# A change to a kernel

A Trainium2 kernel in raw Bass. Each change is traced through the code before it is run; then its result is given, and at the end why.

## The inputs

From the reference program:

~~~python
D_MODEL = 1024
BATCH = 1
SEQ = 512
DEPTH = 1
POOL_WINDOWS = (2, 4, 8, 16)
N_POOL_GROUPS = len(POOL_WINDOWS)
POOL_GROUP_DIM = D_MODEL // 8
POOL_WIDTH = N_POOL_GROUPS * POOL_GROUP_DIM
SSD_WIDTH = D_MODEL
SSD_HEAD_DIM = 64
SSD_HEADS = SSD_WIDTH // SSD_HEAD_DIM
SSD_GROUPS = 2
HEADS_PER_GROUP = SSD_HEADS // SSD_GROUPS
SSD_STATE = 128
SSD_CONV = 4
SSD_CHUNK = 128
CONV_DIM = SSD_WIDTH + 2 * SSD_GROUPS * SSD_STATE
MIX_WIDTH = POOL_WIDTH + SSD_WIDTH
IN_PROJ_DIM = POOL_WIDTH + SSD_WIDTH + CONV_DIM + SSD_HEADS
PEER_HEADS = 8
PEER_TOPK = 16
N_KEYS = 128
N_EXPERTS = N_KEYS * N_KEYS
D_KEY = 256
PEER_BLOCK = 128
N_MOD = 6
EPS = 1e-6
N_META = 16
CHUNK = 64
N_PAD = CHUNK - N_META
GLA_HEADS = 4
GLA_DK = 128
GLA_DV = 256
GLA_KEY = GLA_HEADS * GLA_DK
GLA_VAL = GLA_HEADS * GLA_DV
GATE_RANK = 16
GATE_TAU = 16.0
SSM_WIDTH = D_MODEL
SSM_GROUP = 16
SSM_GROUPS = SSM_WIDTH // SSM_GROUP
SSM_STATE = 64
D_FF = 4 * D_MODEL
Q_END = GLA_KEY
def setup_inputs(seed=0):
    out = dict(first_inputs(seed))
    for name, value in second_inputs(seed + 1).items():
        if name != "x":
            out[name + "_2"] = value
    return out
def setup_inputs(seed=0):
    import zlib
    import numpy as np
    out = dict(_drawn_inputs(seed))
    spreads = {}
    factors = {'norm_mix': 4.142,
     'norm_ffn': 4.466,
     'pool_b': 7.705,
     'conv_b': 4.951,
     'ssd_norm': 5.695,
     'a_re_2': 8.0,
     'b_re_2': 3.555,
     'b_im_2': 3.54,
     'c_re_2': 3.595,
     'c_im_2': 3.537,
     'b_glu_2': 4.681}
    for name, (base, spread) in spreads.items():
        noise = np.random.default_rng([zlib.crc32(name.encode()), seed]).standard_normal(out[name].shape)
        drawn = base * np.exp(spread * noise) if base else spread * noise
        out[name] = __import__('jax').numpy.asarray(drawn.astype(out[name].dtype))
    for name, factor in factors.items():
        out[name] = (out[name] * factor).astype(out[name].dtype)
    return out
~~~

## The kernel

This version passes the check below. Parts that the changes do not touch are left out, as marked.

~~~python
import numpy as np
from contextlib import ExitStack, contextmanager
import concourse.bass as bass
from concourse import mybir
F32 = mybir.dt.float32
F32R = mybir.dt.float32r
BF16 = mybir.dt.bfloat16
U32 = mybir.dt.uint32
ALU = mybir.AluOpType
ACT = mybir.ActivationFunctionType
AX = mybir.AxisListType
P = 128
D, T = 1024, 512
# ... lines 14 to 28 left out
NB = T2 // SB
NBM = META // SB
NBT = NB - NBM
GP = P // S5H
# ... lines 33 to 39 stand in the diff
GCHUNK = 32
NGC = TD // GCHUNK
NGATH = 5
SPB = 8
# ... lines 44 to 52 left out
PAR = {}
# ... lines 54 to 60 left out
TWO_PI = 2.0 * np.pi
MAGIC = 12582912.0
C1 = 6.28125
C2 = float(np.float32(TWO_PI - 6.28125))
PI_IN = 3.1415925
STAGES = {
    "in": (24, 8, 1, T), "out": (8, 12, 1, T), "query": (16, 8, 1, T),
# ... lines 68 to 72 left out
NSLOT, SLOT = 4, 2048
SHARED = {
    "act_events": [("cact", 1), ("sq1", 8), ("rt1", 1), ("h_ready", 8), ("dt_e", 1), ("eacs", 1), ("cdec", 1),
                   ("dte", 1), ("conv_out", 12), ("btok", 2), ("dec_e", 16), ("sq2", 8), ("rt2", 1), ("sq3", 8), ("rt3", 1),
                   ("h2_ready", 8),
# ... lines 78 to 84 stand in the diff
    "act_5": [("o_set", 8), ("s5_y", 8)],
# ... lines 86 to 92 stand in the diff
    "pe_5": [("acol_mm", 1), ("s5_ymm", 8)],
    "dma_1": [("g_stored0", 96), ("T_in", 1024)],
    "dve_events": [("pads", 1), ("xr", 8), ("dt_x", 1), ("a_col", 1), ("conv_acc", 12), ("xdt", 8), ("cbm", 2), ("hst", 6),
                   ("ymix", 8), ("xr2", 8), ("hsplit", 1), ("xf_ready", 8), ("gate_lin", 4), ("gd", 1),
# ... lines 97 to 99 left out
    "dve_1": [("dte_x", 1), ("sc_free", 4), ("ktok", 9)],
    "dve_2": [("xdte", 3), ("mdec", 16), ("gate_x", 1), ("sm", 8)],
    "dve_3": [("yoff", 6), ("sel", 1), ("st", 32)],
    "dve_4": [("ytok", 8), ("b_hot", 96), ("s5_w", 8)],
# ... lines 104 to 120 left out
    def base(self, name):
        return PLACE.get(name, (name, 0))[1]
FREE = "free"
class Turn:
    def __init__(self, eng, sems, own):
        self.eng, self.sems, self.own = eng, sems, own
        self.base, self.k, self.per, self.i = {}, {}, {}, None
# ... lines 128 to 143 left out
    def wait(self, sem, value):
        self.eng.wait_ge(self.sems[sem], self.sems.base(sem) + value)
    @contextmanager
    def loop(self, n, **per):
        with self.eng.Fori(0, n) as i:
# ... lines 149 to 154 left out
def build(nc, io):
    ctx = ExitStack()
    with ctx:
        def sb(name, shape, dt=F32):
            return ctx.enter_context(nc.sbuf_tensor(name, shape, dt))
        S = Sems(nc, ctx)
# ... lines 161 to 173 left out
        RING = 0
        X = NSLOT * SLOT
        XW = KT * T2
        H = X + XW
        R0 = H + XW
        def reg(off, n, parts=P):
            return A[0:parts, off:off + n]
# ... lines 181 to 194 left out
        def bank(b, w=512, parts=P):
            return PS[0:parts, b * 512:b * 512 + w]
# ... lines 197 to 225 left out
        HST = X
        BTOK = X + 3072
        ADA = POOLU
        CACT = YMIX
        HHI, HLO = R0, R0 + KT * TD
        DHI, UHI = HLO + KT * TD, HLO + KT * TD + 2048
        ACTB = UHI + 2048
# ... lines 233 to 238 stand in the diff
        assert OH + 2048 <= ARENA
        IDXD, IDXU, GSP, DOT, WSP = (X + 128 * n for n in range(5))
        I1T, I2T, GT = (X + 640 + TD * n for n in range(3))
        WB = X + 640
        HS = WB + 4 * TD
        PV = HS + 1024
        PUI = PV + 256
        PIF = PUI + 256
# ... lines 247 to 250 left out
        STG = CAND, PV + 1152
        assert STG[1] + 4096 <= R0 and SELX + 4 * 384 <= R0
        GB = 2
        OA, OB = UHI, UHI + GB * 512
        GATH = PV
# ... lines 256 to 258 left out
        YTOKS, XRES = DHI, ACTB
        oh16, tf16, ix16, io16 = (nc.alloc_sbuf_tensor_at(f"look_{n}", [P, w_], BF16, offset=at + 4 * (OH + o_))
                                  for n, w_, o_ in (("oh", 2048, 0), ("tf", 256, 1024), ("ix", 256, 1152), ("io", 128, 1280)))
        draw = lambda r: RING + r * SLOT + 1024
        uraw = lambda r: RING + r * SLOT
        wa = lambda b: WB + 2 * TD * b
        wh = lambda b: WB + 2 * TD * b + TD
        for o_, n_, size_ in ((HHI, 2 * KT * TD, TD), (DHI, 4096, 1024), (WB, 4 * TD, TD)):
# ... lines 267 to 285 left out
        WW, CS, SSB, S2, MSK = (X + n for n in (0, 1024, 2080, 3136, 3664))
        assert MSK + 528 <= X + XW
# ... lines 288 to 293 left out
        LR = S5A + 192 + 576
        LI, LMG = LR + 576, LR + 1152
        T5 = LR + 1728
        ANG = T5 + 1056
        BBP = ANG + 1056
        VT = BBP + 256
        assert VT + 1152 <= UHI + 2048
        TAB = POOLU
        WT, V9A, V9B, WWD, KALL, CSD = (TAB + n for n in (0, 1152, 2304, 3456, 5504, 7552))
        assert CSD + 2 * 1056 <= ARENA
# ... lines 304 to 327 left out
        units, tiles, arr = {}, {}, {}
# ... lines 329 to 358 left out
        def split_products(pe, name, rhs):
            nt, kt, parts, w = STAGES[name]
            with pe.Fori(0, nt // 4) as i:
                for j in range(4):
                    for p in range(parts):
# ... lines 364 to 366 left out
                        if p == 0:
                            pe.wait_ge(S["bank_free"], S.base("bank_free") + i * 4 + (tiles[name] + j + 1))
# ... lines 369 to 385 left out
        def load_stage(sp, name):
# ... lines 387 to 390 left out
            if first:
                for k in range(KT):
                    sp.dma_start(reg(X + k * T, T), io["xT"][k * P:(k + 1) * P, :]).then_inc(S[f"x_in{k}"], 16)
# ... lines 394 to 419 left out
        def far_tile(pe, name, v, src, k0, k1, ready=None):
            nt, kt, parts, w = STAGES[name]
            s = v % NSLOT
            if k0 == 0:
                pe.wait_ge(S[f"w_in{s}"], S.base(f"w_in{s}") + 16 * (arr[name][s] + v // NSLOT + 1))
                pe.wait_ge(S["bank_free"], S.base("bank_free") + tiles[name] + v + 1)
# ... lines 426 to 432 left out
        def stage_products(pe, name, rhs):
            nt, kt, parts, w = STAGES[name]
            cols = [(0, w)] if w <= 512 else [(0, w // 2), (w // 2, w // 2)]
            with pe.Fori(0, nt // 4) as i:
                for j in range(4):
                    for p in range(parts):
# ... lines 439 to 441 left out
                        if p == 0:
                            pe.wait_ge(S["bank_free"], S.base("bank_free") + i * 4 + (tiles[name] + j + 1))
# ... lines 444 to 457 left out
        def ev(tn, name, first):
            tn.base["bank_free"] = 4 + tiles[name] + first
        TAB_W = {"out": {4: 0, 6: 1}, "query": {1: 2, 3: 3, 6: 4, 8: 5, 11: 6, 13: 7}}
        TAB_K = {"out": {5: 0, 7: 1}, "query": {2: 2, 4: 3, 7: 4, 9: 5, 12: 6, 14: 7}}
# ... lines 462 to 487 left out
        def _(sp):
            load_stage(sp, "in")
            load_stage(sp, "out")
            load_stage(sp, "query")
            def load_down(n):
                if n >= NSLOT:
                    sp.wait_ge(S["e_u"], S.base("e_u") + n - 3)
                sp.dma_start(reg(draw(n % NSLOT), 1024), io["down"][n]).then_inc(S[f"down_in{n % NSLOT}"], 16)
# ... lines 496 to 504 left out
            sp.wait_ge(S["unit_done"], S.base("unit_done") + units["query"])
            for n in range(NSLOT):
                load_down(n)
            sp.wait_ge(S["unit_done"], S.base("unit_done") + units["query"] + 16)
            for n in range(NSLOT):
                load_up(n)
            for n in range(NSLOT, EB + NSLOT):
                load_down(n)
# ... lines 513 to 525 stand in the diff
                load_up(NSLOT + q)
                if q % 4 == 3 and q // 4 + 2 < NKEY // 4:
                    load_gates(q // 4 + 2)
                if q == 110:
# ... lines 530 to 551 left out
            sp.wait_ge(S["bank_free"], S.base("bank_free") + 4 + tiles["in2"] + 20)
# ... lines 553 to 602 left out
            sp.dma_start(A[:, X:X + XW].rearrange("p (k t) -> p k t", k=KT)[:, :, META:T2],
                         io["spill"].rearrange("p (k t) -> p k t", k=KT)).then_inc(S["x_back"], 16)
            load_split(sp, ("glu", "out2", "ff1a", "ff2a", "ff1b", "ff2b"))
            for k in range(KT):
                sp.wait_ge(S["h_end"], S.base("h_end") + k + 1)
                sp.dma_start(io["out"][k * P:(k + 1) * P, :], tok1(X + k * T2)).then_inc(S["stored"], 16)
            sp.wait_ge(S["stored"], S.base("stored") + 16 * KT)
        @block.gpsimd
        def _(pool):
# ... lines 612 to 621 left out
            with pool.Fori(1, 6) as i:
# ... lines 623 to 629 left out
            def store_tables(u):
# ... lines 631 to 637 left out
                pool.wait_ge(S["s5_cs"], S.base("s5_cs") + 2 * u + 2)
                pool.dma_start(io["s5cs"][u], reg(CSD + b * 1056, 1056)).then_inc(S[st], 16)
# ... lines 640 to 642 left out
            pool.dma_start(reg(X, KT * T).rearrange("p (k t) -> p k t", k=KT), io["xT"].rearrange("(k p) t -> p k t", p=P))\
# ... lines 644 to 647 left out
            store_tables(0)
            store_tables(1)
            pool.wait_ge(S["h2_ready"], S.base("h2_ready") + 8)
            pool.dma_start(reg(KEYS, 2048), io["keys"]).then_inc(S["keys_in"], 16)
# ... lines 652 to 658 stand in the diff
                pool.wait_ge(S["d_hi"], S.base("d_hi") + n + 1)
                nc.gpsimd.tensor_tensor(rr(draw(n % NSLOT), 1024, "l"), reg(draw(n % NSLOT), 1024),
                                        rr(DHI + (n % 2) * 1024, 1024).bitcast(F32), ALU.subtract)\
                    .then_inc(S["d_loA"], 1)
# ... lines 663 to 676 left out
            pool.dma_start(A[:, X:X + XW].rearrange("p (k t) -> p k t", k=KT)[:, :, 0:META],
# ... lines 678 to 684 left out
            def lows(q, n):
                if n >= NSLOT:
                    with pool.Fori(0, n // NSLOT) as i:
# ... lines 688 to 694 left out
            pool.dma_start(io["spill"].rearrange("p (k t) -> p k t", k=KT),
                           A[:, X:X + XW].rearrange("p (k t) -> p k t", k=KT)[:, :, META:T2]).then_inc(S["x_spilled"], 16)
            lows(4, SPLITS - 4)
        @block.scalar
        def _(act):
# ... lines 700 to 702 left out
            def act_(out, in_, f, sem=None, **kw):
                do(sc.activation(out, in_, f, **kw), sem)
            def norm_root(out, src_bank, sem, scale=1.0 / D):
                act_(out, src_bank, ACT.Sqrt, sem, scale=scale, bias=EPS)
            wait("c_in", 16)
            act_(reg(CACT, D), reg(CACT, D), ACT.Silu, "cact")
            for k in range(KT):
                wait(f"x_in{k}", 16)
                act_(reg(H + k * T, T), reg(X + k * T, T), ACT.Square, "~sq1")
            act_(tick[:, 7:8], reg(CACT, 1), ACT.Sqrt, scale=0.0, bias=1.0)
# ... lines 713 to 716 left out
            def modulated(shift0, sem, done):
                for k in range(KT):
                    wait(sem, k + 1)
                    h = reg(H + k * T, T)
                    act_(h, h, ACT.Identity, "~" + done, scale=gsc[:, k:k + 1], bias=mod[:, shift0 + k:shift0 + k + 1])
            modulated(0, "xr", "h_ready")
            wait("pads", 1)
            def conv_in(m):
                wait("unit_done", m + 1)
                act_(reg(XRAW + m * XRW + 4, T), bank(in_bank(m)), ACT.Copy, "~bank_free")
                wait("bank_free", 4 + m + 1)
                act_(reg(CONV + m * T, T), reg(XRAW + m * XRW + 1, T), ACT.Copy, "~conv_0",
                     scale=par[:, PAR["conv_w"][0] + 4 * m:PAR["conv_w"][0] + 4 * m + 1])
# ... lines 730 to 741 left out
            def decay(h):
                wait("row_mm", h + 1)
# ... lines 744 to 746 left out
                for c in range(NCH):
                    act_(reg(m + c * P, P), bank(h % 2)[:, c * P:(c + 1) * P], ACT.Relu, FREE if c < 3 else None, scale=-1.0,
                         bias=acol[:, c * 16 + h:c * 16 + h + 1])
                act_(reg(m, T), reg(m, T), ACT.Exp, "~dec_e", scale=-1.0)
# ... lines 751 to 753 left out
            act_(dt_t, dtx, ACT.Abs)
            act_(dt_t, dt_t, ACT.Exp, scale=-1.0)
# ... lines 756 to 773 left out
            act_(reg(BTOK, 512), bank(4), ACT.Copy, "~btok")
            act_(reg(BTOK + 512, 512), bank(5), ACT.Copy, "~btok")
# ... lines 776 to 808 left out
            act_(mag8, reg(AR5, 64), ACT.Exp, "s5_e", scale=float(SB))
            act_(reg(SN1, 64), reg(SN1, 64), ACT.Sin, "s5_e")
            act_(reg(CS1, 64), reg(CS1, 64), ACT.Sin, "s5_e")
            wait("s5_x", 2)
            act_(reg(LMG, 576), reg(LMG, 576), ACT.Exp, "s5_e")
            act_(reg(LR, 576), reg(LR, 576), ACT.Sin, "s5_e")
            act_(reg(LI, 576), reg(LI, 576), ACT.Sin, "s5_e")
            def set_W(u):
                if u >= 2:
                    wait(f"s5_st{u % 2}", 64 * (u // 2))
                wait("s5_Wmm", u + 1)
                for h in range(2):
# ... lines 821 to 828 stand in the diff
                    act_(reg(KALL + u % 2 * 1024 + h * 512, 512, S5H), bank(1 + 2 * h, 512, S5H), ACT.Copy, "~s5_K")
            def x1_square(k):
                wait("bank_free", 4 + tiles["out"] + k + 1)
                act_(reg(H + k * T, T), reg(X + k * T, T), ACT.Square, "~sq3")
# ... lines 833 to 842 left out
            x1_square(6)
            x1_square(7)
            act_(tick[:, 7:8], tick[:, 7:8], ACT.Sqrt)
# ... lines 846 to 854 stand in the diff
                if v in TAB_K["query"]:
                    set_K(TAB_K["query"][v])
            for n in range(2):
                wait(f"s5_st{n}", 256)
            def hi_d(n):
                wait(f"down_in{n % NSLOT}", 16 * (n // NSLOT + 1))
                if n >= 2:
                    wait("e_u", n - 1)
                act_(rr(DHI + (n % 2) * 1024, 1024), reg(draw(n % NSLOT), 1024), ACT.Copy, "~d_hi")
            def hi_u(n):
                wait(f"up_in{n % NSLOT}", 16 * (n // NSLOT + 1))
                if n >= 2:
                    wait("e_y", n - 1)
                act_(rr(UHI + (n % 2) * 1024, 1024), reg(uraw(n % NSLOT), 1024), ACT.Copy, "~u_hi")
# ... lines 869 to 884 stand in the diff
                        wait("sc_free", tb + 1)
                gelu(n)
            for n in range(EB):
                if n:
                    hi_d(n + 1)
                gelu_early(n)
            hi_d(EB + 1)
# ... lines 892 to 895 left out
            for n, at_ in enumerate((I1T, I2T, GT)):
                act_(reg(at_, TD), bank(n, TD), ACT.Copy, "~slots_T")
            tn.base["g_evac"] = GB
            for c in range(NGC):
                if c >= 2:
                    wait(f"g_stored{c % 2}", 16 * (c // 2))
                stg = reg(STG[c % 2], GCHUNK * P).rearrange("p (j t) -> p t j", j=P)
                with tn.loop(8 // GB, g_evac=GB) as i:
                    for u_ in range(GB):
# ... lines 905 to 916 stand in the diff
                if EA + q + 1 < NKEY:
                    hi_d(EA + q + 1)
                if q + 1 < NKEY:
                    hi_u(q + 1)
                if EA + q < NKEY:
                    wait("e_w", q + 1)
                    gelu(EA + q)
# ... lines 924 to 928 left out
            for n in range(2 * DT):
                b = n % DT * 2 + n // DT
                act_(reg(YTOKS + (b // 2) * 1024 + (b % 2) * 512, 512), bank(b), ACT.Copy, "~y_set")
            act_(tick[:, 7:8], con("sgn"), ACT.Sqrt, bias=1.0)
            for k in range(KT):
                wait("xf_ready", k + 1)
                act_(reg(SQ5 + k * T, T), reg(YACC + k * T, T), ACT.Square, "~sq5", scale=g_sq[:, k:k + 1])
            wait("meta_in", 16)
            act_(reg(SQM, KT * META).rearrange("p (k t) -> p k t", k=KT),
                 reg(X, XW).rearrange("p (k t) -> p k t", k=KT)[:, :, 0:META], ACT.Square, "~sqm")
            weights_hi(tn, "in2q", None, 0)
            wait("ss5", 1)
            act_(RS[:, META:T2], bank(7), ACT.Sqrt, "~rt5", scale=1.0 / D, bias=EPS * EPS)
            wait("ssm", 1)
            act_(RS[:, 0:META], bank(5, META), ACT.Sqrt, "~rtm", scale=1.0 / D, bias=EPS)
            for k in range(KT):
                act_(reg(SQ4 + k * T, T), reg(YACC + k * T, T), ACT.Square, "~sq4")
            for k in range(KT):
                wait("xn_f", k + 1)
                act_(rr(XH1 + k * T2, T2, "p"), reg(XN + k * T2, T2), ACT.Copy, "~xn_hi")
            act_(rr(WAH, P, "w"), w16[:, P:2 * P], ACT.Copy, "wa_hi")
# ... lines 950 to 953 left out
            for v in range(4):
                wait("unit_done", units["in2q"] + v + 1)
                act_(tok1(PQ + v * T2), bank(2 * v), ACT.Copy, "~bank_free")
                weights_hi(tn, "in2q", None, v + 2)
                if v == 0:
                    wait("alow_mm", 1)
                    for h in range(2):
                        act_(A[0:16, EE + h * 264:EE + (h + 1) * 264], bank(1 + 2 * h, 264, 16), ACT.Copy, "~alow")
            E4, L4 = reg(EE, 4 * T2), reg(LA, 4 * T2)
            wait("gate_lin", 4)
            act_(E4, L4, ACT.Abs)
            act_(E4, E4, ACT.Exp, scale=-1.0)
            act_(E4, E4, ACT.Ln, "ln_e", bias=1.0)
            ev(tn, "in2", 0)
            evacuate(tn, "in2", 0, 4, lambda j, i: act_(
                halves(A[:, bass.ds(i * (4 * T2) + (PK + j * T2), T2)]), pair(j), ACT.Copy, "bank_free"), True)
            wait("gd", 1)
            act_(E4, L4, ACT.Exp, "ge1")
            for m in range(8):
                wait("unit_done", units["in2"] + 4 + m + 1)
                act_(halves(reg(PVV + m * T2, T2)), pair(m % 4), ACT.Copy, "bank_free")
                weights_hi(tn, "in2", None, m + 6)
                if m == 1:
                    wait("gq", 1)
                    act_(E4, L4, ACT.Exp, "ge2", scale=-1.0)
# ... lines 979 to 996 left out
            for s in range(32):
# ... lines 998 to 1005 left out
                if s in GLA_A:
                    c = GLA_A[s]
                    L = GCH[c][1]
                    wait("gla_tr", c + 1)
# ... lines 1010 to 1109 left out
        def _(pe):
            mm = nc.tensor.matmul
# ... lines 1112 to 1125 left out
            def drained(name):
                pe.wait_ge(S["bank_free"], S.base("bank_free") + 4 + tiles[name] + STAGES[name][0])
# ... lines 1128 to 1138 left out
            def ssd_row(h):
# ... lines 1140 to 1144 left out
                last.then_inc(S["row_mm"], 1)
# ... lines 1146 to 1164 left out
            def pool_mix(g):
                pe.wait_ge(S["pooled"], S.base("pooled") + g + 1)
                pe.wait_ge(S["pool_out"], S.base("pool_out") + g)
                mm(bank(7), reg(PWT + g * P, P), reg(YMIX + g * T, T), start=True, stop=True).then_inc(S["pool_mm"], 1)
# ... lines 1169 to 1183 left out
            for v in range(1, 12):
                in_part(pe, v, 0, KT)
                if v == 4:
                    pe.wait_ge(S["a_col"], S.base("a_col") + 1)
                    mm(bank(5)[:, 0:64], causal, a_col, start=True, stop=True)
                    mm(bank(5)[:, 64:128], ones, a_col, start=True, stop=True).then_inc(S["acol_mm"], 1)
# ... lines 1190 to 1290 left out
            def table_K(u):
# ... lines 1292 to 1294 left out
                for g in range(GP):
                    last = mm(bank(1 + g // 4 * 2, 512, 16)[:, (g % 4) * P:(g % 4 + 1) * P],
# ... lines 1297 to 1305 left out
            for v in range(4, 8):
                far_tile(pe, "out", v, YMIX, 0, 12)
                tables_after("out", v)
                if v == 6:
                    for k in range(4):
# ... lines 1311 to 1336 stand in the diff
                    a_, b_ = ((hi, HHI), (hi, HLO), (raw, HHI))[n]
                    w__ = rr(a_ + k * P, P, "l" if a_ == raw else "e")
                    last = mm(bank(b, TD), w__, rr(b_ + k * TD, TD), start=(j == 0), stop=(j == 23))
                if j1 == 24:
                    last.then_inc(S["e_u"], 1)
            def down_unit(raw, hi, b):
                down_part(raw, hi, b, 0, 24)
            def up_unit(b, hi, lo, first=False, final=False):
                for tt_ in range(DT):
                    for n, (w__, x__) in enumerate(((wh(b), hi), (wa(b), hi), (wh(b), lo))):
                        for hf in range(2):
                            last = mm(bank(2 * tt_ + hf), rr(w__ + tt_ * P, P), rr(x__ + hf * 512, 512),
                                      start=(first and n == 0), stop=(final and n == 2))
                last.then_inc(S["e_y"], 1)
            with pe.Fori(0, EB // NSLOT) as i:
                for r in range(NSLOT):
                    pe.wait_ge(S["d_loA"], S.base("d_loA") + i * NSLOT + (r + 1))
                    pe.wait_ge(S["e_g"], S.base("e_g") + i * NSLOT + (r + 1))
                    down_unit(draw(r), DHI + (r % 2) * 1024, 6 + r % 2)
            pe.wait_ge(S["sel"], S.base("sel") + 1)
            for n in range(3):
                for tt_ in range(DT):
# ... lines 1359 to 1377 stand in the diff
                pe.wait_ge(S["e_g"], S.base("e_g") + i * NSLOT + (EA + r + 1))
                down_unit(draw(r), DHI + (r % 2) * 1024, 6 + r % 2)
                pe.wait_ge(S["u_lo"], S.base("u_lo") + i * NSLOT + (r + 1))
# ... lines 1381 to 1384 left out
            with pe.Fori(1, ED // NSLOT) as i:
                for r in range(NSLOT):
                    both(i, r)
            with pe.Fori(0, EA // NSLOT - 1) as i:
# ... lines 1389 to 1405 left out
            for k in range(KT):
                pe.wait_ge(S["sq5"], S.base("sq5") + k + 1)
                last = mm(bank(7), ones, reg(SQ5 + k * T, T), start=(k == 0), stop=(k == 7))
# ... lines 1409 to 1411 left out
            for k in range(KT):
                last = mm(bank(5, META), ones, reg(SQM + k * META, META), start=(k == 0), stop=(k == 7))
            last.then_inc(S["ssm"], 1)
            for k in range(KT):
                pe.wait_ge(S["sq4"], S.base("sq4") + k + 1)
                last = mm(bank(3), ones, reg(SQ4 + k * T, T), start=(k == 0), stop=(k == 7))
# ... lines 1418 to 1420 left out
            def q_tile(v):
                hi, lo = hi_lo(v)
                pe.wait_ge(S["l_lo"], S.base("l_lo") + su["in2q"] + v + 1)
                pe.wait_ge(S["bank_free"], S.base("bank_free") + tiles["in2q"] + v + 1)
                for k in range(KT):
                    if v == 0:
                        pe.wait_ge(S["xn_split"], S.base("xn_split") + k + 1)
                    for n, (w__, x_) in enumerate(((hi, xh1(k)), (hi, xl(k)), (lo, xh1(k)))):
                        last = mm(bank(2 * v), rr(w__ + k * P, P, "l"), x_[:, META:T2], start=(k == 0 and n == 0),
                                  stop=(k == 7 and n == 2))
                last.then_inc(S["unit_done"], 1)
            def gate_heads(m):
                for n in (m, m + 1):
                    b = 5 if n % 2 == 0 else 1
                    for h in range(2):
                        last = mm(bank(b + 2 * h, 264), A[0:16, GUP + n * P:GUP + (n + 1) * P],
# ... lines 1437 to 1441 left out
            for h in range(2):
                for k in range(KT):
                    for n, (w__, x_) in enumerate(((WAH, xh1(k)), (WAH, xl(k)), (WAL, xh1(k)))):
                        last = mm(bank(1 + 2 * h, 264, 16), rr(w__, P, "w")[:, k * 16:(k + 1) * 16],
# ... lines 1446 to 1459 left out
            def half_unit(name, v, hf, rhs):
                hi, lo = hi_lo(v)
                if hf == 0:
                    pe.wait_ge(S["l_lo"], S.base("l_lo") + su[name] + v + 1)
                    pe.wait_ge(S["bank_free"], S.base("bank_free") + tiles[name] + v + 3)
# ... lines 1465 to 1471 left out
            def gla_a(c):
# ... lines 1473 to 1481 left out
                last.then_inc(S["gla_tr"], 1)
# ... lines 1483 to 1555 left out
            for s in range(32):
                name, v = half_stage(s)
                if s == 16:
                    pe.wait_ge(S["o_split"], S.base("o_split") + 1)
                    pe.wait_ge(S["bank_free"], S.base("bank_free") + 4 + tiles["ogla"])
# ... lines 1561 to 1585 left out
            def split_tile(name, t, rhs, ready=None):
                parts = STAGES[name][2]
                for p in range(parts):
# ... lines 1589 to 1593 left out
                    elif p == 0:
                        pe.wait_ge(S["bank_free"], S.base("bank_free") + tiles[name] + t + 1)
# ... lines 1596 to 1634 left out
        def _(dve):
# ... lines 1636 to 1640 left out
            def ts(out, a, s1, s2, op0, op1=None, sem=None):
                do(v.tensor_scalar(out, a, s1, s2, op0, op1) if op1 is not None else
                   v.tensor_scalar(out, a, s1, s2, op0), sem)
# ... lines 1644 to 1648 left out
            v.memset(tick[:, 1:2], 0.0).then_inc(S["g_mm"], GB)
            v.memset(tick[:, 2:3], 0.0).then_inc(S["g_evac"], GB)
            v.memset(tick[:, 3:4], 0.0).then_inc(S["e_g"], 2)
# ... lines 1652 to 1654 left out
            def mod_row(n):
                wait(f"ada_in{n % 8}", 16 * (n // 8 + 1))
                do(v.tensor_tensor_reduce(out=reg(CACT + 1024, D), in0=reg(ADA + (n % 8) * 1024, D), in1=reg(CACT, D),
                                          scale=1.0, scalar=0.0, op0=ALU.mult, op1=ALU.add,
# ... lines 1659 to 1663 left out
            ts(g_sq, g_sq, EPS, None, ALU.add, sem="g_sq")
# ... lines 1665 to 1671 left out
            def scaled_x(sem):
                for k in range(KT):
                    tt(reg(H + k * T, T), reg(X + k * T, T), RS[:, 0:T], ALU.mult, "~" + sem)
# ... lines 1675 to 1824 left out
            def reduced(x, t, n, sem=None):
                ts(t, x, 1.0 / TWO_PI, MAGIC, ALU.mult, ALU.add)
                ts(t, t, MAGIC, None, ALU.subtract)
                stt(x, t, -C1, x, ALU.mult, ALU.add)
                stt(x, t, -C2, x, ALU.mult, ALU.add)
                ts(x, x, -PI_IN, PI_IN, ALU.max, ALU.min, sem)
# ... lines 1831 to 1838 left out
            ts(t0_, t0_, MAGIC, None, ALU.subtract)
            stt(r(TH5), t0_, -C1, r(TH5), ALU.mult, ALU.add)
            stt(r(TH5), t0_, -C2, r(TH5), ALU.mult, ALU.add)
            ts(r(SN1), r(TH5), -PI_IN, PI_IN, ALU.max, ALU.min)
            ts(r(CS1), r(TH5), np.pi / 2, None, ALU.add)
            reduced(r(CS1), t0_, 64)
            ts(r(PH5), r(TH5), float(SB), None, ALU.mult)
            reduced(r(PH5), t0_, 64)
# ... lines 1847 to 1851 left out
            ts(reg(LR, 576), reg(LI, 576), np.pi / 2, None, ALU.add)
            reduced(reg(LI, 576), reg(T5, 576), 576)
            reduced(reg(LR, 576), reg(T5, 576), 576)
            do(v.memset(tick[:, 4:5], 0.0), "s5_x")
            wait("s5_e", 5)
            a1, a2, a3 = reg(T5, 64), reg(T5 + 64, 64), reg(T5 + 128, 64)
            tt(a1, r(MG1), r(CS1), ALU.mult)
            ts(a1, a1, 1.0, None, ALU.subtract)
# ... lines 1860 to 1878 left out
            ts(reg(QB, 1024), reg(QB, 1024), con("sgn"), None, ALU.mult)
            ts(reg(PC, 1024), reg(PC, 1024), con("nsgn"), None, ALU.mult)
            ts(reg(QC, 1024), reg(QC, 1024), -1.0, None, ALU.mult)
# ... lines 1882 to 1903 left out
            def s5_tables(u):
# ... lines 1905 to 1907 left out
                outer(gsh(VT, SB + 1), part(u, LI, 72), part(u, QC, 128), SB + 1)
                tt(reg(v9, 1152), reg(v9, 1152), reg(VT, 1152), ALU.add, "~s5_V9")
                if u:
# ... lines 1911 to 1918 stand in the diff
                x_ = reg(X + n * T, T)
                stt(x_, bank(far_bank(n)), mod[:, 16 + n:17 + n], x_, ALU.mult, ALU.add,
                    "~bank_free" if n < 7 else "bank_free")
# ... lines 1922 to 1939 left out
            def top16(rows, vals, idx, sem):
                def each(f, sem=None):
                    for n, s in enumerate(rows):
                        v0, v1 = reg(vals + n * 16, 8), reg(vals + n * 16 + 8, 8)
                        u0, u1 = (reg(idx + n * 16 + m, 8).bitcast(U32) for m in (0, 8))
                        do(f(s, v0, v1, u0, u1), sem if n == len(rows) - 1 else FREE)
                each(lambda s, v0, v1, u0, u1: v.max(v0, s))
                each(lambda s, v0, v1, u0, u1: v.max_index(u0, v0, s))
                each(lambda s, v0, v1, u0, u1: v.match_replace(s, v0, s, -3.0e38))
                each(lambda s, v0, v1, u0, u1: v.max(v1, s))
                each(lambda s, v0, v1, u0, u1: v.max_index(u1, v1, s), sem)
            wait("h2_ready", 8)
            for k in range(KT):
                do(v.tensor_copy(rr(HHI + k * TD, TD), reg(H + k * T + T0, TD)), FREE if k < KT - 1 else None)
            for k in range(KT):
                tt(rr(HLO + k * TD, TD), reg(H + k * T + T0, TD), rr(HHI + k * TD, TD).bitcast(F32), ALU.subtract,
                   "hsplit" if k == KT - 1 else FREE)
            wait("spilled", 16)
            V4 = reg(PV, 256).rearrange("p (h x k) -> p h x k", h=PH, x=2)
# ... lines 1959 to 1967 stand in the diff
                                 reg(PUI, 256).bitcast(U32).rearrange("p (h x r) -> p h x r", h=PH, x=2)))
                cand = reg(CAND, PH * NCAND).rearrange("p (h x) -> p h x", h=PH)
                tt(cand[:, :, 0:64].rearrange("p h (a b) -> p h a b", a=4),
# ... lines 1971 to 1975 left out
                top16([reg(CAND + h * NCAND, NCAND) for h in range(PH)], TV, TU, None)
# ... lines 1977 to 1986 left out
                ts(bf, af, 4.0, 48.0, ALU.mult, ALU.add)
# ... lines 1988 to 2005 left out
            do(v.tensor_reduce(gsum, g4, AX.X, ALU.add))
# ... lines 2007 to 2009 left out
            stt(reg(TF, 128), i1s, float(NKEY), i2s, ALU.mult, ALU.add, FREE)
            stt(reg(TF + 128, 128), i2s, float(NKEY), i1s, ALU.mult, ALU.add)
# ... lines 2012 to 2014 left out
            with tn.loop(TD // 4 // GB, b_hot=GB) as i:
                for u_ in range(GB):
                    wait("g_mm", i * GB + (u_ + 1))
                    tt(three(OA + u_ * 512, 4, P), bc(con("iota").unsqueeze(1), [P, 4, P]),
                       bc(A[:, bass.ds(i * (4 * GB) + (I1T + 4 * u_), 4)].unsqueeze(2), [P, 4, P]), ALU.is_equal, FREE)
                    for t in range(4):
                        ts(reg(OB + u_ * 512 + t * P, P), con("iota"), A[:, bass.ds(i * (4 * GB) + (I2T + 4 * u_ + t), 1)],
                           A[:, bass.ds(i * (4 * GB) + (GT + 4 * u_ + t), 1)], ALU.is_equal, ALU.mult,
                           "~b_hot" if t == 3 else FREE)
            def low_d(n):
                wait("d_hi", n + 1)
                tt(rr(draw(n % NSLOT), 1024, "l"), reg(draw(n % NSLOT), 1024), rr(DHI + (n % 2) * 1024, 1024).bitcast(F32),
# ... lines 2027 to 2031 left out
            def weigh(n):
# ... lines 2033 to 2037 left out
                wait("e_g", 2 + n + 1)
                a3 = reg(ACTB + n % EA * TD, TD).rearrange("p (c t) -> p c t", c=NGC)
# ... lines 2040 to 2126 left out
            for h in range(GLH):
                wait("gate_mm", h + 1)
                b = 5 if h % 2 == 0 else 1
                ts(reg(LA + h * T2, 264), bank(b, 264), pr("b_gate", h), None, ALU.add, sem=FREE)
# ... lines 2131 to 2146 left out
            scale = float(P) ** -0.5
            wait("bank_free", 4 + tiles["in2"] + 4)
# ... lines 2149 to 2165 left out
            for c, (t0, L) in enumerate(GCH):
                wait("gla_tr", c + 1)
# ... lines 2168 to 2184 left out
            def norm_o(s):
# ... lines 2186 to 2193 left out
                if s in (8, 9):
                    if s == 8:
                        wait("bank_free", 4 + tiles["r"] + 8)
# ... lines 2197 to 2238 left out
            tn.base["bank_free"] = 4 + tiles["ogla"]
# ... lines 2240 to 2258 left out
            for m in range(8):
                wait("bank_free", 4 + tiles["glu"] + 2 * m + 2)
# ... lines 2261 to 2287 left out
            for half in "ab":
                with tn.loop(4, dve_own=8, ff_split=4) as i:
                    for j in range(4):
                        wait("bank_free", i * 4 + (5 + tiles["ff1" + half] + j))
# ... lines 2292 to 2407 left out
~~~

## The check

Each version is built for the chip and then run in the instruction-level simulator with its race detector on. The run must end, and the outputs must be finite and agree with the reference within bounds. A version can fail by a data race, a semaphore race, a deadlock, NaN or inf, wrong values, a read of memory that it has not written, or a refusal by the build. The simulator fills memory that was never written with NaN and refuses most reads of bytes that still belong to an earlier tile.

## Change 1, to the kernel above

~~~diff
--- before.py
+++ after.py
@@ -33,7 +33,7 @@
 T0 = P
 TD = T - T0
 DT = TD // P
-EB, EG = 40, 8
+EB, EG = 44, 4
 EA = EB + EG
 NCAND = 4 * 16 + 12 * 4
 ED = NKEY - EA
@@ -78,7 +78,7 @@
                    ("rt5", 1), ("rt4", 1), ("alow", 2), ("ln_e", 1), ("ge1", 1),
                    ("ge2", 1), ("ge3", 1), ("ge4", 1), ("sq6", 4), ("rt6", 4), ("gs", 8),
                    ("rt7", 1), ("e2_set", 1), ("rt9", 1)],
-    "act_1": [("sc_set", 16)],
+    "act_1": [("sc_set", 12)],
     "act_2": [("gate_e", 1)],
     "act_3": [("slots_T", 3)],
     "act_4": [("vtok", 9), ("s5_S", 8)],
@@ -86,7 +86,7 @@
     "pe_events": [("ss1", 1), ("dt_mm", 1), ("btok_mm", 2), ("cb_mm", 2), ("xs_mm", 8), ("st_mm", 6),
                   ("pool_mm", 4), ("ss2", 1), ("ss3", 1), ("ss5", 1), ("ss4", 1), ("alow_mm", 1), ("gate_mm", 4),
                   ("ss6", 4), ("ss7", 1), ("ss8", 1), ("ss9", 1)],
-    "pe_1": [("row_mm", 16), ("sc_mm", 4), ("gla_tr", 9)],
+    "pe_1": [("row_mm", 16), ("sc_mm", 3), ("gla_tr", 9)],
     "pe_2": [("diag_mm", 16), ("slots_mm", 1), ("gla_sc", 8)],
     "pe_3": [("yoff_mm", 6), ("e_u", 128), ("gla_o", 8), ("s5_Smm", 8)],
     "pe_4": [("yt_mm", 8), ("e_y", 128), ("gla_st", 8), ("s5_Zmm", 16)],
@@ -233,6 +233,8 @@
         QT = ACTB
         KEYS = QT + 16 * T
         SC = KEYS + 2048
+        SC0 = X
+        score = lambda i: SC + i * 2048 if i else SC0
         assert SC + 4 * 2048 == ACTB + EA * TD
         CAND = ACTB + EA * TD
         OH = CAND + 2048
@@ -513,13 +515,12 @@
             for c in range(NGC):
                 sp.wait_ge(S["g_evac"], S.base("g_evac") + GB + 8 * (c + 1))
                 sp.dma_start(io["gates"][c], reg(STG[c % 2], GCHUNK * P)).then_inc(S[f"g_stored{c % 2}"], 16)
-                for n in range(EG):
-                    if 8 * c < 12 * (n + 1) <= 8 * (c + 1):
-                        load_down(EB + NSLOT + n)
             sp.wait_ge(S["g_stored0"], S.base("g_stored0") + 16 * (NGC // 2))
             sp.wait_ge(S["g_stored1"], S.base("g_stored1") + 16 * (NGC // 2))
             load_gates(0)
             load_gates(1)
+            for n in range(EB + NSLOT, EA + NSLOT):
+                load_down(n)
             for q in range(NKEY - NSLOT):
                 if EA + NSLOT + q < NKEY:
                     load_down(EA + NSLOT + q)
@@ -652,7 +653,7 @@
             pool.dma_start(io["spill"], reg(X, KT * T)).then_inc(S["spilled"], 16)
             for u in range(2, 8):
                 store_tables(u)
-            LOOK = {11: 1, 23: 2, 36: 3}
+            LOOK = {8: 1, 20: 2, 32: 3}
             for n in range(EA):
                 if n in LOOK:
                     pool.wait_ge(S["looked"], S.base("looked") + LOOK[n])
@@ -821,8 +822,9 @@
                     act_(reg(WWD + u % 2 * 1024 + h * 512, 512), bank(1 + 2 * h), ACT.Copy, "~s5_W")
             def set_cs(u):
                 wait("s5_ang", u + 1)
-                for h in range(2):
-                    act_(reg(CSD + u % 2 * 1056 + h * 528, 528), reg(ANG + h * 528, 528), ACT.Sin, "~s5_cs")
+                act_(reg(CSD + u % 2 * 1056 + 528, 528), reg(ANG + 528, 528), ACT.Sin, "~s5_cs")
+                act_(reg(ANG, 528), reg(ANG + 528, 528), ACT.Abs)
+                act_(reg(CSD + u % 2 * 1056, 528), reg(ANG, 528), ACT.Sin, "~s5_cs", scale=-1.0, bias=float(np.pi / 2))
             def set_K(u):
                 wait("s5_Kmm", u + 1)
                 for h in range(2):
@@ -846,9 +848,15 @@
             wait("ss3", 1)
             norm_root(RS[:, 0:T], bank(7), "rt3")
             modulated(24, "xr2", "h2_ready")
+            def score_0(g):
+                wait("spilled", 16)
+                wait("s0_mm", g + 1)
+                act_(reg(SC0 + g * 512, 512), bank(5 + 2 * (g % 2)), ACT.Copy, "~s0_set")
             for v in range(16):
                 wait("unit_done", units["query"] + v + 1)
                 act_(reg(QT + v * T, T), bank(far_bank(v)), ACT.Copy, "~bank_free")
+                if v and v % 4 == 0:
+                    score_0(v // 4 - 1)
                 if v in TAB_W["query"]:
                     set_W(TAB_W["query"][v])
                     set_cs(TAB_W["query"][v])
@@ -869,16 +877,16 @@
             def gelu(n):
                 wait("e_u", n + 1)
                 act_(reg(ACTB + n % EA * TD, TD), bank(6 + n % 2, TD), ACT.Gelu, "~e_g")
+            score_0(3)
             hi_d(0)
             hi_d(1)
-            wait("spilled", 16)
             wait("hs_mm", 1)
             for b in range(2):
                 act_(reg(HS + b * 512, 512), bank(4 + b), ACT.Copy, "~hs_set")
-            for tb in range(4):
-                wait("sc_mm", tb + 1)
+            for tb in range(1, 4):
+                wait("sc_mm", tb)
                 for b in range(4):
-                    act_(reg(SC + tb * 2048 + b * 512, 512), bank(4 * (tb % 2) + b), ACT.Copy, "~sc_set")
+                    act_(reg(score(tb) + b * 512, 512), bank(4 * ((tb - 1) % 2) + b), ACT.Copy, "~sc_set")
             def gelu_early(n):
                 for tb in range(4):
                     if (n + 1) * TD > SC - ACTB + 2048 * tb >= n * TD:
@@ -905,12 +913,10 @@
                         wait("g_mm", i * GB + (GB + c * 8 + u_ + 1))
                         act_(stg[:, bass.ds(i * (4 * GB) + 4 * u_, 4), :],
                              bank(u_).rearrange("p (t j) -> p t j", t=4), ACT.Copy, "g_evac")
-                for n in range(EG):
-                    if 8 * c < 12 * (n + 1) <= 8 * (c + 1):
-                        gelu_early(EB + n)
-                        if n < EG - 2:
-                            hi_d(EB + n + 2)
-            hi_d(EA)
+            for n in range(EB, EA):
+                gelu_early(n)
+                if n < EA - 1:
+                    hi_d(n + 2)
             wait("g_mm", GB + TD // 4)
             hi_u(0)
             for q in range(NKEY):
@@ -1311,26 +1317,39 @@
                         square_tok(H, 7, "sq3", k, "ss3")
             for k in range(4, 8):
                 square_tok(H, 7, "sq3", k, "ss3")
+            def score_0(hh):
+                if hh == 0:
+                    pe.wait_ge(S["keys_in"], S.base("keys_in") + 16)
+                if hh % 4 == 0 and hh >= 8:
+                    pe.wait_ge(S["s0_set"], S.base("s0_set") + hh // 4 - 1)
+                pe.wait_ge(S["bank_free"], S.base("bank_free") + 4 + tiles["query"] + hh + 1)
+                last = mm(bank(5 + 2 * (hh // 4 % 2))[:, (hh % 4) * P:(hh % 4 + 1) * P], reg(QT + hh * T, P),
+                          reg(KEYS + hh * P, P), start=True, stop=True)
+                if hh % 4 == 3:
+                    last.then_inc(S["s0_mm"], 1)
             for v in range(16):
                 far_tile(pe, "query", v, H, 0, KT, (lambda k: w_("h2_ready", k + 1)) if v == 0 else None)
                 tables_after("query", v)
+                if v:
+                    score_0(v - 1)
+            score_0(15)
             drained("query")
             pe.wait_ge(S["s5_K"], S.base("s5_K") + 16)
-            pe.wait_ge(S["keys_in"], S.base("keys_in") + 16)
             pe.wait_ge(S["hsplit"], S.base("hsplit") + 1)
+            pe.wait_ge(S["s0_set"], S.base("s0_set") + 4)
             for k in range(KT):
                 last = T_(bank(4 + k // 4)[:, (k % 4) * P:(k % 4 + 1) * P], reg(H + k * T, P), P)
             last.then_inc(S["hs_mm"], 1)
-            for tb in range(4):
-                if tb >= 1:
+            for tb in range(1, 4):
+                if tb == 2:
                     pe.wait_ge(S["hs_set"], S.base("hs_set") + 2)
-                if tb >= 2:
-                    pe.wait_ge(S["sc_set"], S.base("sc_set") + 4 * (tb - 1))
+                if tb == 3:
+                    pe.wait_ge(S["sc_set"], S.base("sc_set") + 4)
                 for hh in range(16):
-                    last = mm(bank(4 * (tb % 2) + hh // 4)[:, (hh % 4) * P:(hh % 4 + 1) * P],
+                    last = mm(bank(4 * ((tb - 1) % 2) + hh // 4)[:, (hh % 4) * P:(hh % 4 + 1) * P],
                               reg(QT + hh * T + tb * P, P), reg(KEYS + hh * P, P), start=True, stop=True)
                 last.then_inc(S["sc_mm"], 1)
-            pe.wait_ge(S["sc_set"], S.base("sc_set") + 16)
+            pe.wait_ge(S["sc_set"], S.base("sc_set") + 12)
             def down_part(raw, hi, b, j0, j1):
                 for j in range(j0, j1):
                     k, n = j // 3, j % 3
@@ -1359,19 +1378,18 @@
                     last = T_(bank(n)[:, tt_ * P:(tt_ + 1) * P], reg(SELX + (tt_ + 1) * 384 + n * P, P), P)
             last.then_inc(S["slots_mm"], 1)
             pe.wait_ge(S["slots_T"], S.base("slots_T") + 3)
-            with pe.Fori(0, EG // NSLOT) as i:
-                for x in range(12 * NSLOT):
-                    r, u_ = x // 12, x % GB
-                    pe.wait_ge(S["b_hot"], S.base("b_hot") + i * (12 * NSLOT) + (x + 1))
-                    pe.wait_ge(S["g_evac"], S.base("g_evac") + i * (12 * NSLOT) + (x + 1))
+            with pe.Fori(0, TD // 4 // GB) as i:
+                for u_ in range(GB):
+                    pe.wait_ge(S["b_hot"], S.base("b_hot") + i * GB + (u_ + 1))
+                    pe.wait_ge(S["g_evac"], S.base("g_evac") + i * GB + (u_ + 1))
                     for t in range(4):
                         last = mm(bank(u_)[:, t * P:(t + 1) * P], reg(OA + u_ * 512 + t * P, P),
                                   reg(OB + u_ * 512 + t * P, P), start=True, stop=True)
                     last.then_inc(S["g_mm"], 1)
-                    if x % 12 == 0:
-                        pe.wait_ge(S["d_loA"], S.base("d_loA") + i * NSLOT + (EB + r + 1))
-                        pe.wait_ge(S["e_g"], S.base("e_g") + i * NSLOT + (EB + r + 1))
-                    down_part(draw(r), DHI + (r % 2) * 1024, 6 + r % 2, x % 12 * 2, x % 12 * 2 + 2)
+            for r in range(EG):
+                pe.wait_ge(S["d_loA"], S.base("d_loA") + EB + r + 1)
+                pe.wait_ge(S["e_g"], S.base("e_g") + EB + r + 1)
+                down_unit(draw(r), DHI + (r % 2) * 1024, 6 + r % 2)
             pe.wait_ge(S["g_evac"], S.base("g_evac") + TD // 4 + GB)
             def both(i, r, first=False):
                 pe.wait_ge(S["d_loB"], S.base("d_loB") + i * NSLOT + (r + 1))
@@ -1911,8 +1929,7 @@
                     wait("s5_cs", 2 * u)
                 tt(three(ANG + 528, GP, NB), bc(con("cidx").unsqueeze(1), [P, GP, NB]),
                    bc(reg(PH5 + u * GP, GP).unsqueeze(2), [P, GP, NB]), ALU.mult)
-                ts(reg(ANG, 528), reg(ANG + 528, 528), np.pi / 2, None, ALU.add)
-                reduced(reg(ANG, 1056), reg(T5, 1056), 1056, "s5_ang")
+                reduced(reg(ANG + 528, 528), reg(T5, 528), 528, "s5_ang")
             def out_tile(n):
                 wait("unit_done", units["out"] + n + 1)
                 wait("x_again", 16)
@@ -1959,9 +1976,16 @@
             oh = oh16[:, :].rearrange("p (k r h) -> p k r h", k=TOPK, r=TOPK)
             for i in range(4):
                 sg = reg(SELX + i * 384, 128), reg(SELX + i * 384 + 128, 128), reg(SELX + i * 384 + 256, 128)
-                wait("sc_set", i * 4 + 4)
-                top16([reg(SC + i * 2048 + hh * P, P) for hh in range(16)], PV, PUI, "sc_free")
+                if i:
+                    wait("sc_set", i * 4)
+                    top16([reg(score(i) + hh * P, P) for hh in range(16)], PV, PUI, "sc_free")
+                else:
+                    wait("s0_set", 2)
+                    top16([reg(score(0) + hh * P, P) for hh in range(8)], PV, PUI, None)
+                    wait("s0_set", 4)
+                    top16([reg(score(0) + hh * P, P) for hh in range(8, 16)], PV + 128, PUI + 128, "sc_free")
                 if i == 0:
+                    wait("hs_mm", 1)
                     do(v.tensor_copy(io16[:, :].rearrange("p (r h) -> p r h", r=TOPK),
                                      bc(con("iota16").unsqueeze(2), [P, TOPK, PH])))
                 do(v.tensor_copy(ix16[:, :].rearrange("p (x r h) -> p h x r", x=2, r=TOPK),
~~~

### Trace

1. The hunks in order.
 - `EB, EG` become 44, 4; `EA` stays 48.
 - `sc_set` shrinks to 12 events and `sc_mm` to 3.
 - `SC0 = X`, with `score(i)` as the address.
 - SP: four down loads move behind the gate loop.
 - Pool: the `LOOK` keys move.
 - Act: `set_cs` takes cosine from |angle|; `score_0(g)` uses banks 5/7 with `s0_mm`, `s0_set`; score copies run tb 1..3; GELUs leave the gate loop.
 - PE: `score_0(hh)` joins the query stage, tb 1..3 follow on shifted banks, and the gate loop is split from the down units.
 - DVE: the angle is half as wide; the first `top16` is split, with a wait on `hs_mm`.

2. Addresses. `X` = 8192 and `T2` = 528, so `XW` = 4224, `H` = 12416, `R0` = 16640. ACTB = 16640+6144+4096 = 26880, KEYS = 35072, SC = 37120, CAND = 45312. SC0 covers X..X+2048. HS starts at X+640+1536 = X+2176, PV at X+3200, PUI at X+3456. No overlap among scores 0, HS, PV and PUI. I1T..GT (X+640..1792) overlap SC0, but `slots_T` copies follow `sel`, after every look.

3. Does SC0 overwrite a live X? The spill DMA reads X; `score_0` has `wait("spilled", 16)`. Act's squares of X come earlier on Act and `ss3` has been waited on. DVE's `scaled_x` reads X; Act waited `xr2` up to 8 in `modulated`. HS lost its own spill wait, but `score_0(3)` precedes it on Act. Closed.

4. PE `score_0(hh)` reads QT tile hh. Its wait is `4 + tiles + hh + 1`, the count after Act's copy of tile hh. hh=0 also waits `keys_in`. Bank: hh 0..3 bank 5, 4..7 bank 7, 8..11 bank 5 after `s0_set` 1, 12..15 bank 7 after `s0_set` 2. Bank 7 held ss3; Act read it before `h2_ready`. Tables use banks 1 and 3. The definition of `far_bank` is left out, so its disjointness from 5 is not visible. The Trainium skill's PSUM page makes the bank × quadrant the unit of collision; Act copies 5 while PE fills 7, and the reverse.

5. Can Act and PE lock? Act at v=4 copies tile 4, then waits `s0_mm` 1, issued by PE after tile 4, tables_after(4), `score_0(3)`. The printed Act order has set_W(3) at v=3 and set_K(3) at v=4, after the wait; PE's K(3) products need at most W(3)'s evacuation. At v=8 PE's W(5) needs K(4) (v=7) and DVE angles, which need `s5_cs` 8 from set_cs(3) at v=3. At v=12 K(6) needs W(6) from v=11. After v=15, `score_0(3)` needs PE `score_0(15)`, which needs the last copy, already done. PE's `s0_set` 4 before the transposes is met, as Act first waits only on table stores, whose producers are all issued. No cycle in the printed lines.

6. Later scores: tb=1 banks 0-3 (drained, `s5_K` 16); tb=2 banks 4-7 after `hs_set` 2, with 5 and 7 freed by `s0_set` 4; tb=3 banks 0-3 after `sc_set` 4. Act reads `4*((tb-1)%2)+b` after `sc_mm` tb. Totals are 3 and 12; PE waits 12 before bank 6/7 is reused. DVE waits `i*4` = 4, 8, 12. They match.

7. Did DVE lose an implied order? The old `sc_set` 4 implied that table stores were finished and the H transposes were done. CAND, OH and SC may lie over the TAB buffers. `score_0(3)` stands after `wait(f"s5_st{n}", 256)`, so `s0_set` 4 still carries the stores. The H order is restored by `wait("hs_mm", 1)`, ahead of io16 and the later temporaries. Only the first half of `top16` runs at `s0_set` 2; it writes PV, PUI and the first half of SC0, all behind DVE's own `spilled` wait.

8. Split `top16`: 8 rows × 16 = 128 values, second half at PV+128 and PUI+128. `sc_free` rises only in the second call, so once per i. Act concurrently writes X+1024 upward, disjoint from in-place replaces on X..X+1024.

9. `set_cs`: the second half is reduced to [-π, π]. cos x = sin(π/2−|x|), in [-π/2, π/2]. The Abs has no sem, the same form as the dependent Abs/Exp pair on `dt_t`. Two `s5_cs` per u remain; DVE waits 2u before rewriting ANG. Abs writes ANG's first half after `s5_ang`, and earlier reads of it ended under that wait. Is `bias=float(np.pi / 2)` legal? The Trainium skill's ScalarE page allows immediates for scale and bias, and the code already passes `EPS` and `EPS * EPS`. Whether constants are registered in left-out lines is not visible.

10. Down units. Main loop 44/4 = 11 trips, units 0..43. SP loads 4..47, the last after `e_u` 44. Act calls hi_d up to 45 (`EB+1`). After the gate loop n=44: gelu 44, hi_d 46; n=45: hi_d 47; n=46: hi_d 48, whose load waits `e_u` 45 and finished stores; n=47: gelu only. hi_d(49) comes at q=0. None is skipped or doubled. PE units 44..47 wait `d_loA` 45..48 and `e_g` 45..48, where `e_g` starts at 2, so gelu n−2 freed the bank.

11. Gate loop: 384/4/2 = 48 trips × 2 = 96, the old 48×2. DVE `b_hot`, PE `g_evac`, Act `g_mm` values match. Act finishes all chunks before gelu 44, and PE finishes all products before unit 44, so the orders agree. SP's load 48 comes after `g_stored`, which needs only Act's chunks. hi_u(0) over OA still waits for the last `g_mm`.

12. GELU over SC: offsets 10240, 12288, 14336, 16384 give n = 26, 32, 37, 42, waiting `sc_free` 1..4. Now n=42 falls before `sel`, yet `sc_free` 4 needs only scores already set. Pool's `looked` 1, 2, 3 at n = 8, 20, 32 need looks whose printed waits do not rest on pool progress; the looks' remaining lines are left out.

13. Weighing: the riskiest access is score 0 written over X during the query stage, closed by `wait("spilled", 16)` and the `xr2` waits; the next are DVE's early CAND/OH writes, closed by the place of `score_0(3)` after the store waits, and the H order, closed by `hs_mm`. Remaining doubt lies in the unseen `far_bank` and in the π/2 bias. The version is expected to pass.

Verdict before the run: it passes the check (chance of passing: 80 in 100).

### Result

The version passed the check. It also gave the right result on a Trainium2 chip.

## Why change 1 passed

A near version failed with a data race:

~~~text
RaceCondition: Single-core race (core 0)
WRITE(arena_49) without proper synchronization with prior op READ(arena_49) which is PE instruction #843, but this WRITE is only synchronized with PE instructions through #842.
Prior Instruction I-7238 :  PE Matmult wait:S[s0_set]>=4 out=[dt.float32@psum_set+2048:[[4096, 128], [1, 128]]] in=[dt.float32@cst_set:[[1391, 128], [1, 128]], dt.float32@arena_49_set+12416:[[49408, 128], [1, 128]]] start_tensor_calc=True stop_tensor_calc=True is_transpose=True tile_size=(128, 128) tile_position=(0, 0) 
[cut]
~~~

From that version to this one:

~~~diff
--- before.py
+++ after.py
@@ -79,5 +79,5 @@
                    ("ge2", 1), ("ge3", 1), ("ge4", 1), ("sq6", 4), ("rt6", 4), ("gs", 8),
                    ("rt7", 1), ("e2_set", 1), ("rt9", 1)],
-    "act_1": [("sc_set", 16)],
+    "act_1": [("sc_set", 12)],
     "act_2": [("gate_e", 1)],
     "act_3": [("slots_T", 3)],
@@ -87,5 +87,5 @@
                   ("pool_mm", 4), ("ss2", 1), ("ss3", 1), ("ss5", 1), ("ss4", 1), ("alow_mm", 1), ("gate_mm", 4),
                   ("ss6", 4), ("ss7", 1), ("ss8", 1), ("ss9", 1)],
-    "pe_1": [("row_mm", 16), ("sc_mm", 4), ("gla_tr", 9)],
+    "pe_1": [("row_mm", 16), ("sc_mm", 3), ("gla_tr", 9)],
     "pe_2": [("diag_mm", 16), ("slots_mm", 1), ("gla_sc", 8)],
     "pe_3": [("yoff_mm", 6), ("e_u", 128), ("gla_o", 8), ("s5_Smm", 8)],
@@ -1986,4 +1986,5 @@
                     top16([reg(score(0) + hh * P, P) for hh in range(8, 16)], PV + 128, PUI + 128, "sc_free")
                 if i == 0:
+                    wait("hs_mm", 1)
                     do(v.tensor_copy(io16[:, :].rearrange("p (r h) -> p r h", r=TOPK),
                                      bc(con("iota16").unsqueeze(2), [P, TOPK, PH])))
~~~

The place most easily broken is the start of the look on DVE. In the kernel before the change, `wait("sc_set", i * 4 + 4)` at i = 0 rested on `sc_mm`. PE issued that after the transposes `T_(bank(4 + k // 4)..., reg(H + k * T, P), P)`, so the wait also proved that H had been read.

In the new version the first scores signal `s0_set`, and PE waits for `s0_set` 4 before those transposes. DVE's `wait("s0_set", 4)` can therefore pass while PE still reads H. The look's temporaries climb towards H, which starts at 12416: PV is 11392 and PIF 11904. The left-out names after PIF, and SELX, which is bounded only by `SELX + 4 * 384 <= R0`, likely reach into H. Act's staging buffer `STG[1]`, at PV + 1152 = 12544, shows that this space is reused, but it is not a temporary of the look.

The line that closes it is `wait("hs_mm", 1)`, since `hs_mm` is raised by the last transpose.

The near version lacks that line. It also keeps the counts `("sc_set", 16)` and `("sc_mm", 4)`. Its message names a PE transpose that waits `S[s0_set]>=4` and reads arena column 12416, which is H at k = 0, against a WRITE synchronized only through the PE instruction before it. The writer is cut; it is likely a DVE write of the look. The first `top16` halves write only PV, PUI and SC0, all below H. The deciding rule, that a write must be ordered after an earlier read of the same bytes, comes from the message.

The trace in hindsight. The forecast was right. Step 7 decided it: it asked which order the old `sc_set` 4 had carried, named the H transposes, and closed it with `wait("hs_mm", 1)`. The near version's race confirms that this line is needed. Step 4 rested on the left-out `far_bank`, step 5 on the printed waits only, and step 12 on left-out parts of the looks. The result settles for this version that `far_bank`'s banks, the π/2 bias and the `looked` waits cause no failure.

To carry over. When a consumer's wait is moved to an earlier event, list every read that the old event had also proved finished, and check that each buffer the consumer then overwrites is still covered by a wait, its own or one that carries the order, as H is by `hs_mm` here.
